# A change to a kernel

A Trainium2 kernel in Tile for eight cores. Each change is traced through the code before it is run; then its result is given, and at the end why.

## The inputs

From the reference program:

~~~python
D_MODEL = 1024
BATCH = 1
SEQ = 256
DEPTH = 1
CHUNK = 64
N_META = 16
EPS = 1e-6
DN_HEADS = 8
DN_HEAD_DIM = 128
DN_QK = DN_HEADS * DN_HEAD_DIM
DN_V = DN_HEADS * DN_HEAD_DIM
CONV_WIDTH = 4
GLA_HEADS = 4
GLA_KEY_DIM = 128
GLA_VAL_DIM = 256
GLA_QK = GLA_HEADS * GLA_KEY_DIM
GLA_V = GLA_HEADS * GLA_VAL_DIM
GLA_RANK = 16
GLA_TAU = 16.0
N_GROUPS = 8
EXPERTS_PER_GROUP = 8
N_EXPERTS = N_GROUPS * EXPERTS_PER_GROUP
TOP_K = 2
D_EXPERT = 512
MOE_BLOCK = 256
IN_SPLITS = (DN_QK, DN_QK, DN_V, DN_V, DN_HEADS, DN_HEADS,
             GLA_QK, GLA_QK, GLA_V, GLA_V, GLA_RANK, D_MODEL, D_MODEL)
D_IN = sum(IN_SPLITS)
kernel_name = 'streaming_hybrid_deltanet_gla_hmoe'
_drawn_inputs = setup_float32
def setup_float32(seed: int = 0) -> dict:
    key = jax.random.key(0)
    ks = jax.random.split(key, 24)
    def nrm(k, shape, scale):
        return jax.random.normal(k, shape, jnp.float32) * scale
    def gain(k, shape):
        return 1.0 + 0.05 * jax.random.normal(k, shape, jnp.float32)
    dt = jnp.exp(jax.random.uniform(ks[5], (DEPTH, DN_HEADS), jnp.float32,
                                    minval=float(np.log(1e-3)), maxval=float(np.log(1e-1))))
    return {
        'x': nrm(ks[0], (BATCH, SEQ, D_MODEL), 1.0),
        'meta_tokens': nrm(ks[1], (N_META, D_MODEL), 1.0),
        'norm_mix': gain(ks[2], (DEPTH, D_MODEL)),
        'w_in': nrm(ks[3], (DEPTH, D_MODEL, D_IN), D_MODEL ** -0.5),
        'conv_dn': nrm(ks[4], (DEPTH, CONV_WIDTH, DN_QK * 2 + DN_V), CONV_WIDTH ** -0.5),
        'a_log': jnp.log(jax.random.uniform(ks[6], (DEPTH, DN_HEADS), jnp.float32, minval=1.0, maxval=16.0)),
        'dt_bias': dt + jnp.log(-jnp.expm1(-dt)),
        'norm_head_dn': gain(ks[7], (DEPTH, DN_HEAD_DIM)),
        'w_proj_dn': nrm(ks[8], (DEPTH, DN_V, D_MODEL), DN_V ** -0.5),
        'w_alpha': nrm(ks[9], (DEPTH, GLA_RANK, GLA_QK), GLA_RANK ** -0.5),
        'b_alpha': nrm(ks[10], (DEPTH, GLA_QK), 0.1),
        'norm_head_gla': gain(ks[11], (DEPTH, GLA_VAL_DIM)),
        'w_proj_gla': nrm(ks[12], (DEPTH, GLA_V, D_MODEL), GLA_V ** -0.5),
        'w_out': nrm(ks[13], (DEPTH, D_MODEL, D_MODEL), D_MODEL ** -0.5),
        'norm_ffn': gain(ks[14], (DEPTH, D_MODEL)),
        'w_group': nrm(ks[15], (DEPTH, D_MODEL, N_GROUPS), D_MODEL ** -0.5),
        'b_group': nrm(ks[16], (DEPTH, N_GROUPS), 0.01),
        'w_router': nrm(ks[17], (DEPTH, D_MODEL, N_EXPERTS), D_MODEL ** -0.5),
        'b_router': nrm(ks[18], (DEPTH, N_EXPERTS), 0.01),
        'w1': nrm(ks[19], (DEPTH, N_EXPERTS, D_MODEL, D_EXPERT), D_MODEL ** -0.5),
        'w3': nrm(ks[20], (DEPTH, N_EXPERTS, D_MODEL, D_EXPERT), D_MODEL ** -0.5),
        'w2': nrm(ks[21], (DEPTH, N_EXPERTS, D_EXPERT, D_MODEL), D_EXPERT ** -0.5),
        'norm_final': gain(ks[22], (D_MODEL,)),
    }
def setup_float32(seed=0):
    import zlib
    import numpy as np
    out = dict(_drawn_inputs(seed))
    spreads = {}
    factors = {'b_group': 5.026, 'b_router': 13.187, 'norm_head_gla': 2.69}
    for name, (base, spread) in spreads.items():
        noise = np.random.default_rng([zlib.crc32(name.encode()), seed]).standard_normal(out[name].shape)
        drawn = base * np.exp(spread * noise) if base else spread * noise
        out[name] = __import__('jax').numpy.asarray(drawn.astype(out[name].dtype))
    for name, factor in factors.items():
        out[name] = (out[name] * factor).astype(out[name].dtype)
    return out
def setup_inputs():
    return {k: jnp.asarray(v).astype(jnp.bfloat16) for k, v in setup_float32(0).items()}
~~~

## The kernel

This version passes the check below. Parts that the changes do not touch are left out, as marked.

~~~python
import numpy as np
from concourse import bass, mybir
F32 = mybir.dt.float32
BF = mybir.dt.bfloat16
HF = mybir.dt.float16
U32 = mybir.dt.uint32
I32 = mybir.dt.int32
AF = mybir.ActivationFunctionType
OP = mybir.AluOpType
AX = mybir.AxisListType
ALLC = ("core_a", "core_b", "hbm")
D = 1024
EPS = 1e-6
CAP = 64
GROUPS = [list(range(8))]
DUMP = None
# ... lines 17 to 33 left out
class Arena:
    def __init__(self, pool, size):
        self.pool, self.holes, self.held = pool, [(0, size)], {}
    def tile(self, shape, dt, name, top=False):
        n = mybir.dt.size(dt)
        for d in shape[1:]:
            n *= d
        n = -(-n // 32) * 32
        holes = list(enumerate(self.holes))
        for i, (o, sz) in holes[::-1] if top else holes:
            if sz >= n:
                if top:
                    self.holes[i:i + 1] = [(o, sz - n)] if sz > n else []
                    o = o + sz - n
                else:
                    self.holes[i:i + 1] = [(o + n, sz - n)] if sz > n else []
                t = self.pool.tile(shape, dt, name=name, offset=o)
                assert name not in self.held, name
                self.held[name] = (o, n)
                return t
        raise ValueError("arena full: %s %d %s" % (name, n, self.holes))
    def free(self, *names):
        for nm in names:
            self.holes.append(self.held.pop(nm))
        self.holes.sort()
        merged = []
        for o, n in self.holes:
            if merged and merged[-1][0] + merged[-1][1] == o:
                merged[-1] = (merged[-1][0], merged[-1][1] + n)
            else:
                merged.append((o, n))
        self.holes = merged
# ... lines 66 to 80 left out
def kernel(tc, ins, outs):
# ... lines 82 to 84 left out
    V, S, G, T = nc.vector, nc.scalar, nc.gpsimd, nc.tensor
    out = outs[0]
    sq = nc.sync
# ... lines 88 to 90 left out
    es = contextlib.ExitStack()
    with es:
        cp = es.enter_context(tc.tile_pool(name="const", bufs=1))
        ps = es.enter_context(tc.tile_pool(name="ps", bufs=7, space=bass.MemoryType.PSUM))
        psy = es.enter_context(tc.tile_pool(name="psy", bufs=1, space=bass.MemoryType.PSUM))
        mp = Arena(es.enter_context(tc.tile_pool(name="arena", bufs=1)), ARENA_BYTES)
        def bank(dt=F32):
            return ps.tile([128, 512 if dt == F32 else 1024], dt, tag="b", name="bk")
        def nosync(inst, *after):
            for a in after:
                tc.add_manual_dep(inst.ins, a.ins.name, mybir.DependencyInfo(mybir.DependencyClass.NoSync, mybir.DependencyReason.DATA), reason="issue order")
            return inst
# ... lines 103 to 107 left out
        S.dma_start(out=x_m[:], in_=ins["meta_tokens"][:, :])
        rwa = cp.tile([20, 128], BF, name="rwa")
        S.dma_start(out=rwa[0:8, :], in_=ins["norm_mix"][0, :].rearrange("(k p) -> k p", p=128))
# ... lines 111 to 114 left out
        G.dma_start(out=cb[:].rearrange("p a b -> p (a b)"), in_=ctab[:, :])
        Cb = {n: cb[:, k, :] for k, n in enumerate(cnames)}
        pid = nc.sync.partition_id()
        gpid = nc.gpsimd.partition_id()
# ... lines 119 to 121 left out
        def paced(dma, depth):
            if len(flight) >= depth:
                tc.add_manual_dep(dma.ins, flight[-depth].ins.name, mybir.DependencyInfo(mybir.DependencyClass.Sync, mybir.DependencyReason.DATA), reason="pacing")
            flight.append(dma)
        def late(inst):
            return tc.keep_in_program_order(inst)
        def wload(name, off, n):
            w = mp.tile([128, 8, n], BF, name="w_" + name)
            paced(sq.dma_start(out=w[:], in_=ins["w_in"][0, :, bass.ds(off, n)].rearrange("(k p) c -> p k c", p=128)), 3)
# ... lines 131 to 142 left out
        w_pd = mp.tile([128, 8, 128], BF, name="w_pd")
        paced(sq.dma_start(out=w_pd[:], in_=ins["w_proj_dn"][0].rearrange("(k p) c -> p k c", p=128)), 3)
        w_pg = mp.tile([128, 8, 128], BF, name="w_pg")
        paced(sq.dma_start(out=w_pg[:], in_=ins["w_proj_gla"][0].rearrange("(k p) c -> p k c", p=128)), 3)
        w_o = mp.tile([128, 8, 128], BF, name="w_o")
        paced(sq.dma_start(out=w_o[:], in_=ins["w_out"][0].rearrange("(k p) c -> p k c", p=128)), 3)
        x_s = mp.tile([128, 2, 128], BF, name="x_s")
        V.tensor_copy(x_s[:], x_t[:, :, bass.ds(vpid * 128, 128)])
        w_ab = mp.tile([128, 8, 2], BF, name="w_ab")
        w_al = cp.tile([16, 128], BF, name="w_al")
        rwb = cp.tile([12, 128], BF, name="rwb")
        ald = cp.tile([128, 2], BF, name="ald")
# ... lines 155 to 162 stand in the diff
            for s in range(3):
                G.dma_start(out=rwa[8 + 4 * s:12 + 4 * s, :], in_=ins["conv_dn"][0, :, bass.ds(s * 1024 + gpid * 128, 128)])
            G.dma_start(out=w_ab[:, :, 0:1], in_=ins["w_in"][0, :, bass.ds(4096 + gpid, 1)].rearrange("(k p) c -> p k c", p=128))
            G.dma_start(out=w_ab[:, :, 1:2], in_=ins["w_in"][0, :, bass.ds(4104 + gpid, 1)].rearrange("(k p) c -> p k c", p=128))
            G.dma_start(out=ald[:, 0:1], in_=ins["a_log"][:, :].partition_broadcast(128).rearrange("p a b -> p (a b)"))
            G.dma_start(out=ald[:, 1:2], in_=ins["dt_bias"][:, :].partition_broadcast(128).rearrange("p a b -> p (a b)"))
            G.dma_start(out=w_lr[:], in_=ins["w_in"][0, :, 7184:7200].rearrange("(k p) c -> p k c", p=128))
            G.dma_start(out=w_al[:], in_=ins["w_alpha"][0])
            G.dma_start(out=rwb[0:8, :], in_=ins["norm_ffn"][0, :].rearrange("(k p) -> k p", p=128))
            G.dma_start(out=rwb[8:9, :], in_=ins["norm_head_dn"][0:1, :])
            G.dma_start(out=rwb[9:10, :], in_=ins["norm_head_gla"][0:1, :])
            G.dma_start(out=rwb[10:11, :], in_=ins["b_alpha"][0:1, :])
            G.dma_start(out=rwb[11:12, :], in_=ins["norm_ffn"][0:1, bass.ds(gpid * 128, 128)])
            G.dma_start(out=w_r[:, 0:8], in_=ins["w_group"][0])
# ... lines 177 to 183 stand in the diff
        we = {}
        def stream(limit=24, reserve=0, after=None):
            while todo and len(we) < limit and mp.room(8192 + reserve):
                nm, e = todo.pop(0)
                w = mp.tile([128, 8, 512] if nm != "w2" else [128, 4, D], BF, name="%s_%d" % (nm, e), top=True)
                src = ins[nm][0, e].rearrange("(k p) f -> p k f", p=128)
                if (nm, e) == ("w2", 7):
                    dma = sq.dma_start(out=w[:, 0:2], in_=src[:, 0:2])
                    nosync(dma, flight[-1])
                    paced(dma, 2)
                    dma = sq.dma_start(out=w[:, 2:4], in_=src[:, 2:4])
                else:
                    dma = sq.dma_start(out=w[:], in_=src)
# ... lines 197 to 199 left out
                if flight:
                    nosync(dma, flight[-1])
                paced(dma, 2)
                we[nm, e] = w
        stream(10)
        epsc = cp.tile([128, 1], F32, name="epsc")
        V.memset(epsc[:], EPS)
        onesb = cp.tile([128, 128], BF, name="onesb")
        V.memset(onesb[:], 1.0)
        onesf = cp.tile([128, 128], F32, name="onesf")
        V.memset(onesf[:], 1.0)
        idb = Cb["id"]
        idh = cp.tile([128, 128], HF, name="idh")
        V.tensor_copy(idh[:], idb)
        C = {}
        for n in ("id", "ui", "pair"):
            C[n] = cp.tile([128, 128], F32, name="f_" + n)
            V.tensor_copy(C[n][:], Cb[n])
            C[n] = C[n][:]
        lm = cp.tile([128, 7, 128], BF, name="lm")
        usb = cp.tile([128, 128], BF, name="usb")
        V.tensor_scalar(usb[:], Cb["lev"], 0.0, None, OP.is_ge)
        seg = cp.tile([128, L], F32, name="seg")
# ... lines 223 to 227 left out
        iof = cp.tile([128, 64], F32, name="iof")
        G.iota(iof[:], [[1, 64]], base=0, channel_multiplier=0, allow_small_or_imprecise_dtypes=True)
        slot = cp.tile([128, 8], F32, name="slot")
# ... lines 231 to 233 left out
        def exp_(o, i, **kw):
            return S.activation(o, i, AF.Exp, **kw)
# ... lines 236 to 241 left out
        def rsqrt_(o, i, scale, n=128):
            S.activation(o, i, AF.Ln, scale=scale, bias=epsc[:n, :])
            return exp_(o, o, scale=-0.5)
        XT = [x_m[:, :], x_t[:, 0, :], x_t[:, 1, :]]
        junk = cp.tile([128, D], BF, name="junk")
# ... lines 247 to 270 left out
        ENG = mybir.EngineType
        ms = tc.manual_schedule(engines={ENG.PE, ENG.Activation, ENG.DVE, ENG.Pool})
# ... lines 273 to 281 left out
        for nm in "kqv":
# ... lines 283 to 436 left out
        colb = cp.tile([128, 12], F32, name="colb")
        V.tensor_copy(colb[:], tp[:, 0:12])
        DC = {}
        def level_a(lv):
            st_ = {"lv": lv, "ts": [t for t in (1, 2, 0) if 1 << lv < NN[t]], "nd": {}, "p": {}}
            for t in st_["ts"]:
                n = NN[t]
                st_["nd"][t] = mp.tile([n, 2, n], HF, name="D%d_%d" % (t, lv))
                st_["p"][t] = bank(HF if lv == 0 else F32)
                if lv == 0:
                    T.transpose(st_["p"][t][0:n, 0:n], ams[t, 0], idh[0:n, 0:n])
# ... lines 448 to 450 left out
        def level_b(st_):
            lv = st_["lv"]
            st_["Q"] = {}
            for t in st_["ts"]:
                n = NN[t]
                if lv == 0:
                    V.tensor_tensor(st_["nd"][t][0:n, 1, :], idb[0:n, 0:n], ams[t, 0], OP.subtract)
                else:
                    q = mp.tile([n, n], HF, name="Q%d_%d" % (t, lv))
                    S.copy(q[0:n, 0:n], st_["p"][t][0:n, 0:n])
                    st_["Q"][t] = q
        def level_c(st_):
            lv = st_["lv"]
            for t in st_["ts"]:
                n = NN[t]
                nd = st_["nd"][t]
                if lv == 0:
                    V.tensor_tensor(nd[0:n, 0, :], idb[0:n, 0:n], st_["p"][t][0:n, 0:n], OP.subtract)
                else:
                    dc, q = DC[t], st_["Q"][t]
                    p1 = bank()
                    T.matmul(p1[0:n, 0:n], dc[0:n, 1, :], q[0:n, 0:n], start=True, stop=True)
                    if 2 << lv >= n:
                        V.tensor_tensor(nd[0:n, 0, :], dc[0:n, 0, :], p1[0:n, 0:n], OP.subtract)
                    else:
# ... lines 476 to 481 stand in the diff
        pgq = projT(W["gq"], lo=16)
        level_c(lv)
        qnT = ft("qnT", L, HF)
# ... lines 485 to 490 stand in the diff
        zst[0][0]()
        lv = level_a(1)
        S.activation(lab[:], pla[:, 0:L], AF.Abs, bias=colb[:, 10:11])
        level_b(lv)
        V.tensor_scalar(la[:], pla[:, 0:L], colb[:, 10:11], None, OP.add)
        pgk = projT(W["gk"])
        exp_(lab[:], lab[:], scale=-1.0)
        level_c(lv)
        ln1p_(lab[:], lab[:])
# ... lines 500 to 507 left out
        V.scalar_tensor_tensor(la[:], la[:], 0.0, lab[:], OP.min, OP.subtract)
# ... lines 509 to 512 left out
        V.tensor_tensor_scan(bb[:], seg[:], la[:], 0.0, OP.mult, OP.add)
# ... lines 514 to 523 left out
        G.tensor_tensor(dm[:], b4, b4[:, :, 31:32].to_broadcast([128, 4, 64]), OP.subtract)
        dl = ft("dl")
        V.tensor_scalar(dl[:, 0:16], bb[:, 0:16], bb[:, 15:16], None, OP.subtract)
        V.tensor_tensor(dl[:, 16:L].rearrange("p (c j) -> p c j", j=64), b4, b4[:, :, 63:64].to_broadcast([128, 4, 64]), OP.subtract)
# ... lines 528 to 570 left out
        def dn_ops(t, e):
            n = NN[t]
            if e is S:
                S.activation(kb_tok[t][0:n, :], tpn[t][0:n, 0:128], AF.Copy, scale=bec[0:n, t:t + 1])
                S.activation(kd_tok[t][0:n, :], tpn[t][0:n, 0:128], AF.Copy, scale=eld[0:n, t:t + 1])
                S.activation(vb[t][0:n, :], tpn[t][0:n, 128:256], AF.Copy, scale=beta[0:n, t:t + 1])
# ... lines 577 to 587 left out
        T.transpose(tp[0:16, 0:128], kdT[:, 0:16], idh[:])
        T.transpose(tp[:, 128:256], kdT[:, 16:144], idh[:])
        T.transpose(tp[:, 256:384], kdT[:, 144:272], idh[:])
# ... lines 591 to 600 left out
        exp_(Eb[:], gcb[:])
        S.copy(gv[:, 1, :], pgv[1][:, 0:256])
        for t in (1, 2):
            pqk[t] = bank()
            T.matmul(pqk[t][:, 0:128], knT[:, OFF[t]:OFF[t] + 128], qnT[:, OFF[t]:OFF[t] + 128], start=True, stop=True)
        level_c(lv)
        Dtb = {t: DC[t][0:NN[t], 0, :] for t in range(3)}
        dn_ops(2, V)
        for t in (1, 2):
            dT[t] = ft("dT%d" % t, 128)
            V.tensor_scalar(dT[t][:], gcb[:, OFF[t]:OFF[t] + 128], gcc[:, t:t + 1], 0.0, OP.subtract, OP.min)
            exp_(dT[t][:], dT[t][:])
# ... lines 613 to 618 stand in the diff
        for c in range(4):
            sf[c], sb[c] = ft("sf%d" % c, 256), ft("sfb%d" % c, 256, BF)
        nwT = {}
        pw = {}
        for t in (1, 2):
            pw[t] = bank()
            T.matmul(pw[t][:, 0:128], kb_tok[t][:], Dtb[t], start=True, stop=True)
        pv0 = bank()
        T.matmul(pv0[0:16, 0:128], Dtb[0], vb[0][0:16, :], start=True, stop=True)
        ps0 = bank()
        T.matmul(ps0[:, 0:256], kd_m[:], gvm[:], start=True, stop=True)
        for t in (1, 2):
            nwT[t] = ft("nwT%d" % t, 128, HF)
            S.activation(nwT[t][:], pw[t][:, 0:128], AF.Copy, scale=-1.0)
# ... lines 633 to 639 left out
        Sn0, Snb0, Snb1 = ft("Sn0", 128), ft("Snb0", 128, BF), ft("Snb1", 128, BF)
# ... lines 641 to 656 left out
        V.scalar_tensor_tensor(Snb1[:], Sn0[:], Eb[:, e:e + 1], pS1[:, 0:128], OP.mult, OP.add)
# ... lines 658 to 690 left out
        pat = {}
        for t in range(2):
            pat[t] = bank()
            T.matmul(pat[t][:, 0:128], ke[:, t * 128:(t + 1) * 128], qe[:, t * 128:(t + 1) * 128], start=True, stop=True)
        at = {}
        for t in range(2):
            at[t] = ft("at%d" % t, 128, HF)
            V.tensor_tensor(at[t][:], pat[t][:, 0:128], Cb["gm"], OP.mult)
# ... lines 699 to 705 left out
        oT = mp.tile([128, 2, 256], HF, name="oT")
# ... lines 707 to 709 left out
        for t, do in ((0, do1), (1, do2)):
            od = ft("od%d" % t, 128, HF)
            V.scalar_tensor_tensor(od[:], do[:], dn_s[t + 1][:, 1:2], szr[:, t, 0, :], OP.mult, OP.mult)
            T.transpose(tpo[:, t * 128:(t + 1) * 128], od[:], idh[:])
        for t in range(2):
            og = ft("og%d" % t, 128, HF)
            V.scalar_tensor_tensor(og[:], pog[t][:, bass.ds(own, 128)], g_s[t][:, 1:2], szr[:, t, 1, :], OP.mult, OP.mult)
            T.transpose(tpg[:, t * 128:(t + 1) * 128], og[:], idh[:])
        S.activation(oT[:, 0, :], tpo[:, 0:256], AF.Copy, scale=colb[:, 8:9])
        o_last = V.tensor_scalar(oT[:, 1, :], tpg[:, 0:256], colb[:, 9:10], None, OP.mult)
        if DUMP:
            DUMP("oT", oT[:])
        sig = {}
        pgt_ = {}
        for nm in ("gd", "gg"):
            pgt_[nm] = projT(W[nm], lo=16)
            sig[nm] = ft("sig" + nm, 256)
        for a_, b_ in zip(sig_steps(sig["gd"][:], pgt_["gd"][:, 0:256]), sig_steps(sig["gg"][:], pgt_["gg"][:, 0:256])):
# ... lines 728 to 734 stand in the diff
        for t in range(2):
            T.transpose(tp[:, t * 128:(t + 1) * 128], x_s[:, t, :], idb[:])
# ... lines 737 to 747 stand in the diff
            if gate is not None:
                prev = T.matmul(pw_[:, 0:8], onesb[:], gate, start=True, stop=True)
            for _ in range(n):
                m = T.matmul(pw_[:], onesb[:], lm[:, 0:4, :], start=True, stop=True)
# ... lines 752 to 759 stand in the diff
        pg = bank()
        for k in range(8):
            T.matmul(pd[:, 0:256], w_pd[:, k, :], G1[:, k, 0:256], start=(k == 0), stop=(k == 7))
        for k in range(8):
            T.matmul(pg[:, 0:256], w_pg[:, k, :], G1[:, k, 256:512], start=(k == 0), stop=(k == 7))
        m1 = mp.tile([128, 256], F32, name="m1")
        V.tensor_tensor(m1[:], pd[:, 0:256], sig["gd"][:], OP.mult)
        m2 = mp.tile([128, 256], F32, name="m2")
        V.tensor_tensor(m2[:], pg[:, 0:256], sig["gg"][:], OP.mult)
        mg = mp.tile([128, 256], HF, name="mg")
# ... lines 770 to 782 stand in the diff
        V.tensor_tensor(hsT[:], p[:, 0:256], xsT[:], OP.add)
        p = bank()
# ... lines 785 to 940 stand in the diff
                for nm in ("w1", "w3", "w2"):
# ... lines 942 to 1031 stand in the diff
                moe(2)
                with tc.If(nblk > 3 * CAP):
                    moe(3)
~~~

## The check

Each version is built for the chip and then run in the instruction-level simulator with its race detector on. The run must end, and the outputs must be finite and agree with the reference within bounds. A version can fail by a data race, a semaphore race, a deadlock, NaN or inf, wrong values, a read of memory that it has not written, or a refusal by the build. The simulator fills memory that was never written with NaN and refuses most reads of bytes that still belong to an earlier tile. Tile gives a tile its slot at its first write; tiles of one tag take their slots in the order in which the code first writes them, while other ready work may be reordered; a deadlock over slots is found when the kernel is built. The race detector takes semaphore waits and drains, with what follows from them, as order. Queue order serves between TensorE's matmuls and transposes, except in the row-tile case below; on another engine it does not order a compute instruction's write after an earlier compute instruction's read, whatever the distance. It also counts as data races, when nothing orders them, two engines on one PSUM bank and 32-partition quadrant, reads included; two matmuls from different row tiles of one tiling mode into one bank and quadrant; and two Pool instructions in which different Q7 cores both read or both write the same 16 partitions, the cores being counted from each operand's start partition. A wait on an engine's compute instruction covers its earlier compute instructions. Most reads of SBUF or PSUM bytes last written under another tensor's name are refused, padding included.

## Change 1, to the kernel above

~~~diff
--- before.py
+++ after.py
@@ -155,8 +155,8 @@
         w_r = cp.tile([128, 72], BF, name="w_r")
         b_r = cp.tile([128, 72], BF, name="b_r")
         g_fin = cp.tile([128, 512], BF, name="g_fin")
-        pidoh = cp.tile([128, 8], F32, name="pidoh")
-        eye8 = nc.inline_tensor(np.eye(8, dtype=np.float32), name="eye8")
+        pidc = cp.tile([128, 1], F32, name="pidc")
+        ranks = nc.inline_tensor(np.arange(8, dtype=np.float32)[:, None], name="ranks")
         w_lr = mp.tile([128, 8, 16], BF, name="w_lr")
         W["lr"] = w_lr
         with nc.allow_non_contiguous_dma(reason="small vectors"):
@@ -177,7 +177,7 @@
             G.dma_start(out=w_r[:, 8:72], in_=ins["w_router"][0])
             G.dma_start(out=b_r[:, 0:8], in_=ins["b_group"][0, :].partition_broadcast(128))
             G.dma_start(out=b_r[:, 8:72], in_=ins["b_router"][0, :].partition_broadcast(128))
-            G.dma_start(out=pidoh[:], in_=eye8[bass.ds(gpid, 1), :].rearrange("a b -> (a b)").partition_broadcast(128))
+            G.dma_start(out=pidc[:], in_=ranks[bass.ds(gpid, 1), :].rearrange("a b -> (a b)").partition_broadcast(128))
             G.dma_start(out=g_fin[0:64, :], in_=ins["norm_final"][0:512].partition_broadcast(64))
             G.dma_start(out=g_fin[64:128, :], in_=ins["norm_final"][512:1024].partition_broadcast(64))
         todo = [(nm, e) for e in range(8) for nm in ("w1", "w3", "w2")]
@@ -476,6 +476,17 @@
                         T.matmul(p1[0:n, n:2 * n], q[0:n, 0:n], dc[0:n, 1, :], start=True, stop=True)
                         V.tensor_tensor(nd[0:n], dc[0:n], p1[0:n, 0:2 * n].rearrange("p (a b) -> p a b", a=2), OP.subtract)
             DC.update(st_["nd"])
+        class Gather:
+            def __init__(self, *dst):
+                self.dst = dst
+                self.es = contextlib.ExitStack()
+                self.cc = self.es.enter_context(tc.collective(replica_groups=GROUPS, shared_outs=list(dst), sems=len(dst)))
+            def send(self, *srcs):
+                pat = srcs[-1]
+                incs = [self.cc.remote_dma_broadcast_einops(d, s_, remote_sem=r, repeat=pat) for d, s_, r in zip(self.dst, srcs, self.cc.sems)]
+                for d, r, inc in zip(self.dst, self.cc.sems, incs):
+                    self.cc.wait_inc(r, inc, acquire=[d])
+                self.es.close()
         lv = level_a(0)
         level_b(lv)
         zevac(1)
@@ -485,6 +496,7 @@
         V.scalar_tensor_tensor(qnT[:], sil["q"][:], 128.0 ** -0.5, ri["q"][:], OP.mult, OP.mult)
         conv("v")
         mp.free(*[a + b for a in ("xc", "y", "sg", "sil", "sqq", "ri", "w_") for b in "kq"], "w_v", "x_t", "x_m", "xn", "gb0", "gb1", "gb2", "de0", "de1", "de2")
+        G1 = mp.tile([128, 8, 512], HF, name="G1")
         pla = bank()
         T.matmul(pla[:, 0:L], w_al[:], lrT[:], start=True, stop=True)
         la, lab, bb = ft("la"), ft("lab"), ft("bb")
@@ -613,6 +625,7 @@
             G.tensor_tensor(dT[t][:], dT[t][:], Cb["ui"], OP.mult)
         qdT = ft("qdT", L, HF)
         G.tensor_tensor(qdT[:], qnT[:], Eb[:], OP.mult)
+        ag1 = Gather(G1[:])
         exp_(eq[:], dmf, scale=1.0 / 16)
         exp_(ek[:], dmf, scale=-1.0 / 16)
         sb, sf = {}, {}
@@ -728,7 +741,7 @@
             a_()
             b_()
         ms.__exit__(None, None, None)
-        keep = ("oT", "siggd", "siggg", "w_pd", "w_pg", "w_o", "x_s")
+        keep = ("oT", "G1", "siggd", "siggg", "w_pd", "w_pg", "w_o", "x_s")
         mp.free(*[n for n in mp.held if n not in keep and n[:3] not in ("w1_", "w2_", "w3_")])
         tp = bank(BF)
         xsT = mp.tile([128, 256], F32, name="xsT")
@@ -737,11 +750,6 @@
         V.tensor_copy(xsT[:], tp[:, 0:256])
         gw = cp.tile([128, 72], F32, name="gw")
         V.tensor_scalar(gw[:], w_r[:], colb[:, 11:12], None, OP.mult)
-        def allgather(dst, src, pat):
-            with tc.collective(replica_groups=GROUPS, shared_outs=[dst], sems=1) as cc:
-                (recv,) = cc.sems
-                inc = cc.remote_dma_broadcast_einops(dst, src, remote_sem=recv, repeat=pat)
-                cc.wait_inc(recv, inc, acquire=[dst])
         def keep_warm(n, gate=None):
             pw_ = bank()
             prev = None
@@ -752,8 +760,7 @@
                 if prev is not None:
                     nosync(m, prev)
                 prev = m
-        G1 = mp.tile([128, 8, 512], HF, name="G1")
-        allgather(G1[:], oT[:].rearrange("p a b -> p (a b)"), "R p f -> S p R f")
+        ag1.send(oT[:].rearrange("p a b -> p (a b)"), "R p f -> S p R f")
         stream(len(we) + 2, after=o_last)
         keep_warm(10)
         pd = bank()
@@ -770,13 +777,13 @@
         mg_i = V.tensor_tensor(mg[:], m1[:], m2[:], OP.add)
         mp.free("G1", "oT", "siggd", "siggg", "m1", "m2", "w_pd", "w_pg")
         G2 = mp.tile([128, 8, 256], HF, name="G2")
-        allgather(G2[:], mg[:], "R p f -> S p R f")
+        Gather(G2[:]).send(mg[:], "R p f -> S p R f")
         stream(len(we) + 1, after=mg_i)
-        pay = mp.tile([128, 274], F32, name="pay")
-        payh = pay[:, 0:128].bitcast(HF)
-        hs = mp.tile([128, 2, 128], F32, name="hs")
+        pay = mp.tile([128, 404], HF, name="pay")
         hsT = mp.tile([128, 256], F32, name="hsT")
         keep_warm(7)
+        ms = tc.manual_schedule(engines={ENG.PE, ENG.Activation, ENG.DVE})
+        ms.__enter__()
         p = bank()
         for k in range(8):
             T.matmul(p[:, 0:256], w_o[:, k, :], G2[:, k, :], start=(k == 0), stop=(k == 7))
@@ -785,156 +792,137 @@
         for t in range(2):
             for k in range(8):
                 T.matmul(p[:, t * 128:(t + 1) * 128], G2[:, k, t * 128:(t + 1) * 128], w_o[:, k, :], start=(k == 0), stop=(k == 7))
-        lg = pay[:, 128:274].rearrange("p (t c) -> p t c", t=2)
         prt = bank()
         for t in range(2):
             T.matmul(prt[:, t * 72:(t + 1) * 72], hsT[:, t * 128:(t + 1) * 128], gw[:], start=True, stop=True)
-        V.tensor_tensor(hs[:].rearrange("p t c -> p (t c)"), p[:, 0:256], x_s[:].rearrange("p t c -> p (t c)"), OP.add)
-        V.tensor_copy(lg[:, :, 0:72], prt[:, 0:144].rearrange("p (t c) -> p t c", t=2))
-        for t in range(2):
-            S.activation(junk[:, 0:128], hs[:, t, :], AF.Square, accum_out=lg[:, t, 72:73])
-        pay_i = V.tensor_copy(payh, hs[:].rearrange("p t c -> p (t c)"))
-        mp.free("G2", "w_o", "x_s", "hs", "hsT", "xsT")
-        G3 = mp.tile([128, 8, 274], F32, name="G3")
+        V.tensor_tensor(pay[:, 0:256], p[:, 0:256], x_s[:].rearrange("p t c -> p (t c)"), OP.add)
+        for t in range(2):
+            S.activation(junk[:, 0:128], pay[:, t * 128:(t + 1) * 128], AF.Square, accum_out=pay[:, 400 + 2 * t:402 + 2 * t].bitcast(F32))
+        pay_i = V.tensor_copy(pay[:, 256:400], prt[:, 0:144])
+        mp.free("G2", "w_o", "x_s", "hsT", "xsT")
+        G3 = mp.tile([128, 8, 404], HF, name="G3")
         keep_warm(6)
-        allgather(G3[:], pay[:], "R p f -> S p R f")
+        Gather(G3[:]).send(pay[:], "R p f -> S p R f")
         stream(24, 50000, after=pay_i)
-        h2 = G3[:, :, 0:128].bitcast(HF).rearrange("p r (t c) -> p r t c", t=2)
-        Lg = mp.tile([128, 146], F32, name="Lg")
-        V.tensor_reduce(Lg[:], G3[:, :, 128:274].rearrange("p r c -> p c r"), AX.X, OP.add)
-        Lg3 = Lg[:].rearrange("p (t c) -> p t c", t=2)
-        if DUMP:
-            DUMP("Lg", Lg[:])
-        rs = mp.tile([128, 2], F32, name="rs")
-        rsqrt_(rs[:], Lg3[:, :, 72], 1.0 / D)
-        lo = mp.tile([128, 2, 72], F32, name="lo")
-        hn = mp.tile([128, 8, 2, 128], HF, name="hn")
-        mx = mp.tile([128, 2, 8], F32, name="mx")
-        mi = mp.tile([128, 2, 8], U32, name="mi")
-        jk8 = mp.tile([128, 8], F32, name="jk8")
-        gsum = mp.tile([128, 2], F32, name="gsum")
-        nm_ = mp.tile([128, 2], F32, name="nm_")
-        gi = mp.tile([128, 2], F32, name="gi")
-        oh = mp.tile([128, 2, 8], F32, name="oh")
-        for t in range(2):
-            V.scalar_tensor_tensor(lo[:, t, :], Lg3[:, t, 0:72], rs[:, t:t + 1], b_r[:], OP.mult, OP.add)
-            S.activation(hn[:, :, t, :], h2[:, :, t, :], AF.Copy, scale=rs[:, t:t + 1])
+        h2 = G3[:, :, 0:256].rearrange("p r (t c) -> p r t c", t=2)
+        def st2(name, shape=(), dt=F32):
+            return mp.tile([128, 2] + list(shape), dt, name=name)
+        def per8(a):
+            return a.unsqueeze(2).to_broadcast([128, 2, 8])
+        def iof8(n=8):
+            return iof[:, 0:n].unsqueeze(1).to_broadcast([128, 2, n])
+        plg = bank()
+        for r in range(8):
+            T.matmul(plg[:, 0:144], idh[:], G3[:, r, 256:400], start=(r == 0), stop=(r == 7))
+        plg3 = plg[:, 0:144].rearrange("p (t c) -> p t c", t=2)
+        ssr, rs = st2("ssr"), st2("rs")
+        V.tensor_reduce(ssr[:], G3[:, :, 400:404].bitcast(F32).rearrange("p r t -> p t r"), AX.X, OP.add)
+        rsqrt_(rs[:], ssr[:], 1.0 / D)
+        lo = st2("lo", [72])
+        mx, mi = st2("mx", [8]), st2("mi", [8], U32)
+        gi, oh, nm_, mine, mr = st2("gi"), st2("oh", [8], BF), st2("nm_"), st2("mine"), st2("mr")
+        for t in range(2):
+            V.scalar_tensor_tensor(lo[:, t, 0:8], plg3[:, t, 0:8], rs[:, t:t + 1], b_r[:, 0:8], OP.mult, OP.add)
+        for t in range(2):
             V.max(mx[:, t, :], lo[:, t, 0:8])
+        for t in range(2):
             V.max_index(mi[:, t, :], mx[:, t, :], lo[:, t, 0:8])
         V.tensor_copy(gi[:], mi[:, :, 0])
+        V.tensor_tensor(oh[:], iof8(), per8(gi[:]), OP.is_equal)
+        p = bank()
+        T.matmul(p[:, 0:8], usb[:], oh[:, 0, :], start=True, stop=True)
+        T.matmul(p[:, 8:16], usb[:], oh[:, 1, :], start=True, stop=False)
+        T.matmul(p[:, 8:16], onesb[:], oh[:, 0, :], start=False, stop=True)
+        p2 = bank()
+        T.matmul(p2[:, 0:8], onesb[:], oh[:, 0, :], start=True, stop=False)
+        T.matmul(p2[:, 0:8], onesb[:], oh[:, 1, :], start=False, stop=True)
+        V.tensor_scalar(mine[:], gi[:], pidc[:], None, OP.is_equal)
+        V.tensor_tensor(mr[:], mine[:], rs[:], OP.mult)
         V.tensor_scalar(nm_[:], mx[:, :, 0], -1.0, None, OP.mult)
-        for t in range(2):
-            V.tensor_scalar(oh[:, t, :], iof[:, 0:8], gi[:, t:t + 1], None, OP.is_equal)
-            rexp0 = exp_(jk8[:], lo[:, t, 0:8], bias=nm_[:, t:t + 1], accum_out=gsum[:, t:t + 1])
-        gw_ = mp.tile([128, 2], F32, name="gw_")
-        V.reciprocal(gw_[:], gsum[:])
-        em = mp.tile([128, 2, 8, 8], F32, name="em")
-        V.tensor_tensor(em[:], lo[:, :, 8:72].rearrange("p t (g e) -> p t g e", g=8),
-                        oh[:].unsqueeze(3).to_broadcast([128, 2, 8, 8]), OP.mult)
-        ei = mp.tile([128, 2, 8], F32, name="ei")
-        V.tensor_reduce(ei[:], em[:].rearrange("p t g e -> p t e g"), AX.X, OP.add)
-        mx2 = mp.tile([128, 2, 8], F32, name="mx2")
-        mi2 = mp.tile([128, 2, 8], U32, name="mi2")
-        for t in range(2):
-            V.max(mx2[:, t, :], ei[:, t, :])
-            V.max_index(mi2[:, t, :], mx2[:, t, :], ei[:, t, :])
-        ti = mp.tile([128, 2, 2], F32, name="ti")
-        V.tensor_copy(ti[:], mi2[:, :, 0:2])
-        dv = mp.tile([128, 2], F32, name="dv")
-        V.tensor_tensor(dv[:], mx2[:, :, 1], mx2[:, :, 0], OP.subtract)
-        rexp = [exp_(dv[:], dv[:])]
-        g12 = mp.tile([128, 2, 2], F32, name="g12")
-        V.tensor_scalar(g12[:, :, 0], dv[:], 1.0, None, OP.add)
-        V.reciprocal(g12[:, :, 0], g12[:, :, 0])
-        V.tensor_tensor(g12[:, :, 0], g12[:, :, 0], gw_[:], OP.mult)
-        V.tensor_tensor(g12[:, :, 1], g12[:, :, 0], dv[:], OP.mult)
-        gt = mp.tile([128, 2, 8], F32, name="gt")
-        gt2 = mp.tile([128, 2, 8], F32, name="gt2")
-        for t in range(2):
-            V.tensor_scalar(gt[:, t, :], iof[:, 0:8], ti[:, t, 0:1], g12[:, t, 0:1], OP.is_equal, OP.mult)
-            V.tensor_scalar(gt2[:, t, :], iof[:, 0:8], ti[:, t, 1:2], g12[:, t, 1:2], OP.is_equal, OP.mult)
-        V.tensor_tensor(gt[:], gt[:], gt2[:], OP.add)
-        ohb = mp.tile([128, 2, 8], BF, name="ohb")
-        V.tensor_copy(ohb[:], oh[:])
-        p = bank()
-        T.matmul(p[:, 0:8], usb[:], ohb[:, 0, :], start=True, stop=True)
-        T.matmul(p[:, 8:16], usb[:], ohb[:, 1, :], start=True, stop=False)
-        T.matmul(p[:, 8:16], onesb[:], ohb[:, 0, :], start=False, stop=True)
-        p2 = bank()
-        T.matmul(p2[:, 0:8], onesb[:], ohb[:, 0, :], start=True, stop=False)
-        T.matmul(p2[:, 0:8], onesb[:], ohb[:, 1, :], start=False, stop=True)
-        keep_warm(6, ohb[:, 0, :])
+        keep_warm(2)
+        cu, sl = st2("cu", [8]), st2("sl")
+        V.tensor_tensor(cu[:], p[:, 0:16].rearrange("p (t g) -> p t g", t=2), oh[:], OP.mult)
+        V.tensor_reduce(sl[:], cu[:], AX.X, OP.add)
         cnt = mp.tile([128, 1], F32, name="cnt")
-        V.tensor_reduce(cnt[:], p2[:, 0:8], AX.X, OP.max)
         cnti = mp.tile([128, 1], I32, name="cnti")
-        V.tensor_copy(cnti[:], cnt[:])
-        cu = mp.tile([128, 2, 8], F32, name="cu")
-        V.tensor_tensor(cu[:], p[:, 0:16].rearrange("p (t g) -> p t g", t=2), oh[:], OP.mult)
-        sl = mp.tile([128, 2], F32, name="sl")
-        V.tensor_reduce(sl[:], cu[:], AX.X, OP.add)
-        V.tensor_tensor(cu[:], oh[:], pidoh[:].unsqueeze(1).to_broadcast([128, 2, 8]), OP.mult)
-        mine = mp.tile([128, 2], F32, name="mine")
-        V.tensor_reduce(mine[:], cu[:], AX.X, OP.add)
-        key = mp.tile([128, 2], F32, name="key")
-        V.scalar_tensor_tensor(key[:], sl[:], 1.0, mine[:], OP.add, OP.mult)
-        V.tensor_scalar(key[:], key[:], -1.0, None, OP.add)
-        if DUMP:
-            DUMP("gt", gt[:])
-            DUMP("key", key[:])
-            DUMP("gi", gi[:])
-        gth = mp.tile([128, 2, 8], HF, name="gth")
-        V.tensor_copy(gth[:], gt[:])
-        nblk = nc.values_load(cnti[0:1, 0:1], min_val=0, max_val=256)
+        jk8, gsum, gw_ = mp.tile([128, 8], F32, name="jk8"), st2("gsum"), st2("gw_")
+        em, ei = st2("em", [8, 8]), st2("ei", [8])
+        mx2, mi2 = st2("mx2", [8]), st2("mi2", [8], U32)
+        ti, dv, g12 = st2("ti", [2]), st2("dv"), st2("g12", [2])
+        gt, gt2, gth = st2("gt", [8]), st2("gt2", [8]), st2("gth", [8], HF)
+        rexp = []
+        def gates_a():
+            for t in range(2):
+                V.scalar_tensor_tensor(lo[:, t, 8:72], plg3[:, t, 8:72], rs[:, t:t + 1], b_r[:, 8:72], OP.mult, OP.add)
+            V.tensor_tensor(em[:], lo[:, :, 8:72].rearrange("p t (g e) -> p t g e", g=8),
+                            oh[:].unsqueeze(3).to_broadcast([128, 2, 8, 8]), OP.mult)
+            V.tensor_reduce(ei[:], em[:].rearrange("p t g e -> p t e g"), AX.X, OP.add)
+            for t in range(2):
+                V.max(mx2[:, t, :], ei[:, t, :])
+            V.tensor_tensor(dv[:], mx2[:, :, 1], mx2[:, :, 0], OP.subtract)
+            for t in range(2):
+                exp_(jk8[:], lo[:, t, 0:8], bias=nm_[:, t:t + 1], accum_out=gsum[:, t:t + 1])
+            rexp.append(exp_(dv[:], dv[:]))
+        def gates_b():
+            for t in range(2):
+                V.max_index(mi2[:, t, :], mx2[:, t, :], ei[:, t, :])
+            V.tensor_copy(ti[:], mi2[:, :, 0:2])
+            V.reciprocal(gw_[:], gsum[:])
+            V.tensor_scalar(g12[:, :, 0], dv[:], 1.0, None, OP.add)
+            V.reciprocal(g12[:, :, 0], g12[:, :, 0])
+            V.tensor_tensor(g12[:, :, 0], g12[:, :, 0], gw_[:], OP.mult)
+            V.tensor_tensor(g12[:, :, 1], g12[:, :, 0], dv[:], OP.mult)
+            V.tensor_tensor(gt[:], iof8(), per8(ti[:, :, 0]), OP.is_equal)
+            V.tensor_tensor(gt2[:], iof8(), per8(ti[:, :, 1]), OP.is_equal)
+            V.tensor_tensor(gt[:], gt[:], per8(g12[:, :, 0]), OP.mult)
+            V.tensor_tensor(gt2[:], gt2[:], per8(g12[:, :, 1]), OP.mult)
+            V.tensor_tensor(gth[:], gt[:], gt2[:], OP.add)
+            V.tensor_reduce(cnt[:], p2[:, 0:8], AX.X, OP.max)
+            V.tensor_copy(cnti[:], cnt[:])
         ob = mp.tile([128, 2, D], BF, name="ob")
         RES = 16384
-        silus = []
         def moe(b):
             before = set(mp.held)
             X = "_b%d" % b
             def mt(shape, dt, name):
                 return mp.tile(shape, dt, name=name + X)
             if b:
-                kb_ = mt([128, 2], F32, "key")
-                V.tensor_scalar(kb_[:], key[:], -float(b * CAP), None, OP.add)
                 sb_ = mt([128, 2], F32, "slb")
                 V.tensor_scalar(sb_[:], sl[:], -float(b * CAP), None, OP.add)
             else:
-                kb_, sb_ = key, sl
+                sb_ = sl
+            selr = mt([128, 2, CAP], HF, "selr")
             sel = mt([128, 2, CAP], BF, "sel")
             for t in range(2):
-                V.tensor_scalar(sel[:, t, :], iof[:], kb_[:, t:t + 1], None, OP.is_equal)
-            p = bank()
-            for k in range(8):
-                for t in range(2):
-                    T.matmul(p[:, k * CAP:(k + 1) * CAP], hn[:, k, t, :], sel[:, t, :], start=(t == 0), stop=(t == 1))
+                V.tensor_scalar(selr[:, t, :], iof[:], sb_[:, t:t + 1], mr[:, t:t + 1], OP.is_equal, OP.mult)
             xg = mt([128, 8, CAP], HF, "xg")
-            V.tensor_tensor(xg[:], p[:].rearrange("p (k s) -> p k s", k=8), colb[:, 0:8].unsqueeze(2).to_broadcast([128, 8, CAP]), OP.mult)
-            p = bank()
+            px = {}
+            for h in range(2):
+                px[h] = bank()
+                for k in range(4):
+                    for t in range(2):
+                        T.matmul(px[h][:, k * CAP:(k + 1) * CAP], h2[:, h * 4 + k, t, :], selr[:, t, :], start=(t == 0), stop=(t == 1))
+            if b == 0:
+                gates_a()
+            for h in range(2):
+                V.tensor_tensor(xg[:, h * 4:(h + 1) * 4, :], px[h][:, 0:256].rearrange("p (k s) -> p k s", k=4),
+                                colb[:, h * 4:h * 4 + 4].unsqueeze(2).to_broadcast([128, 4, CAP]), OP.mult)
+            if b == 0:
+                gates_b()
             for t in range(2):
-                T.matmul(p[0:64, 0:8], sel[:, t, :], gth[:, t, :], start=(t == 0), stop=(t == 1))
-            gsl = mt([64, 8], F32, "gsl")
-            V.tensor_copy(gsl[:], p[0:64, 0:8])
+                V.tensor_scalar(sel[:, t, :], iof[:], sb_[:, t:t + 1], mine[:, t:t + 1], OP.is_equal, OP.mult)
             Y = psy.tile([128, 512], F32, tag="Y", name="Y")
-            for h in range(2):
-                for t in range(2):
-                    T.matmul(Y[h * 64:(h + 1) * 64, :], sel[:, t, :], h2[:, h * 4:(h + 1) * 4, t, :],
-                             start=(t == 0), stop=False)
             if b == 0:
                 stream(reserve=RES)
             v1 = mt([128, 2], F32, "v1")
-            V.tensor_scalar(v1[:], sb_[:], 0.0, None, OP.is_ge)
             v2 = mt([128, 2], F32, "v2")
-            V.tensor_scalar(v2[:], sb_[:], float(CAP), None, OP.is_lt)
-            V.tensor_tensor(v1[:], v1[:], v2[:], OP.mult)
             pos = mt([128, 2], F32, "pos")
-            V.scalar_tensor_tensor(pos[:], gi[:], float(CAP), sb_[:], OP.mult, OP.add)
-            V.scalar_tensor_tensor(pos[:], pos[:], 1.0, v1[:], OP.add, OP.mult)
-            V.tensor_scalar(pos[:], pos[:], -1.0, None, OP.add)
-            posb = mt([128, 2, 128], F32, "posb")
-            pT = mt([128, 2, 128], F32, "pT")
+            posb = mt([128, 2, 128], HF, "posb")
+            pT = mt([128, 256], F32, "pT")
             us = mt([128, 8, 256], BF, "us")
-            pre_si = nosync(S.preload_act_table_set("silu_and_others"), *rexp) if b == 0 else late(S.preload_act_table_set("silu_and_others"))
-            ph, hid = {}, {}
+            gsl = mt([64, 8], F32, "gsl")
+            late(S.preload_act_table_set("silu_and_others"))
+            ph, hid, hT_ = {}, {}, {}
             def load(e):
                 if b == 0:
                     return
@@ -942,90 +930,125 @@
                     w = mp.tile([128, 8, 512] if nm != "w2" else [128, 4, D], BF, name="%s_%d%s" % (nm, e, X), top=True)
                     sq.dma_start(out=w[:], in_=ins[nm][0, e].rearrange("(k p) f -> p k f", p=128))
                     we[nm, e] = w
-            def up(e):
-                ph[e] = bank()
-                for k in range(8):
+            def up(e, ks, lo_=0, hi=512):
+                for k in ks:
                     for a, nm in ((0, "w1"), (1, "w3")):
-                        T.matmul(ph[e][a * 64:(a + 1) * 64, :], xg[:, k, :], we[nm, e][:, k, :], start=(k == 0), stop=(k == 7))
-                si = mt([64, 512], F32, "si%d" % e)
-                silus.append(nosync(S.activation(si[:], ph[e][0:64, :], AF.Silu), pre_si))
-                hid[e] = mt([64, 512], BF, "hid%d" % e)
-                V.scalar_tensor_tensor(hid[e][:], si[:], gsl[:, e:e + 1], ph[e][64:128, :], OP.mult, OP.mult)
+                        T.matmul(ph[e][a * 64:(a + 1) * 64, lo_:hi], xg[:, k, :], we[nm, e][:, k, lo_:hi], start=(k == 0), stop=(k == 7))
+            def act(e, lo_=0, hi=512):
+                n = hi - lo_
+                si = mt([64, n], F32, "si%d_%d" % (e, lo_))
+                S.activation(si[:], ph[e][0:64, lo_:hi], AF.Silu)
+                hid[e, lo_] = mt([64, n], BF, "hid%d_%d" % (e, lo_))
+                V.scalar_tensor_tensor(hid[e, lo_][:], si[:], gsl[:, e:e + 1], ph[e][64:128, lo_:hi], OP.mult, OP.mult)
+            def turn(e, lo_=0, hi=512):
+                n = (hi - lo_) // 128
+                pt = bank(BF)
+                for f in range(n):
+                    T.transpose(pt[:, f * 64:(f + 1) * 64], hid[e, lo_][:, f * 128:(f + 1) * 128], idb[0:64, 0:64])
+                h_ = mt([128, n, CAP], BF, "hidT%d_%d" % (e, lo_))
+                V.tensor_copy(h_[:].rearrange("p f s -> p (f s)"), pt[:, 0:n * 64])
+                for f in range(n):
+                    hT_[e, lo_ // 128 + f] = h_[:, f, :]
+                mp.free("si%d_%d%s" % (e, lo_, X), "hid%d_%d%s" % (e, lo_, X))
             def down(e):
-                pt = bank(BF)
-                for f in range(4):
-                    T.transpose(pt[:, f * 64:(f + 1) * 64], hid[e][:, f * 128:(f + 1) * 128], idb[0:64, 0:64])
-                hT_ = mt([128, 4, CAP], BF, "hidT%d" % e)
-                V.tensor_copy(hT_[:].rearrange("p f s -> p (f s)"), pt[:, 0:256])
                 for f in range(4):
                     for h in range(2):
-                        T.matmul(Y[h * 64:(h + 1) * 64, :], hT_[:, f, :], we["w2", e][:, f, h * 512:(h + 1) * 512],
+                        T.matmul(Y[h * 64:(h + 1) * 64, :], hT_[e, f], we["w2", e][:, f, h * 512:(h + 1) * 512],
                                  start=False, stop=(e == 7 and f == 3))
                 sfx = "" if b == 0 else X
                 mp.free("w1_%d%s" % (e, sfx), "w3_%d%s" % (e, sfx), "w2_%d%s" % (e, sfx))
-                for nm in ("si", "hid", "hidT"):
-                    mp.free("%s%d%s" % (nm, e, X))
+                mp.free(*[n for n in mp.held if n.startswith("hidT%d_" % e)])
                 if b == 0:
                     stream(reserve=RES)
-            with tc.manual_schedule(engines={ENG.PE}):
-                load(0)
-                for e in range(8):
-                    if e < 7:
-                        load(e + 1)
-                    up(e)
-                    if 0 < e < 7:
-                        down(e - 1)
-                    if e == 6:
-                        down(6)
-                    if e == 2:
-                        pp = bank()
-                        for t in range(2):
-                            V.tensor_scalar(posb[:, t, :], onesf[:], pos[:, t:t + 1], None, OP.mult)
-                            T.matmul(pp[:, t * 128:(t + 1) * 128], posb[:, t, :], C["id"], start=True, stop=True)
-                        V.tensor_copy(pT[:].rearrange("p t c -> p (t c)"), pp[:, 0:256])
+            load(0)
+            for e in range(7):
+                load(e + 1)
+                ph[e] = bank()
+                up(e, range(0, 6))
+                if e:
+                    turn(e - 1)
+                up(e, range(6, 8))
+                if e == 0:
+                    pg_ = bank()
+                    for t in range(2):
+                        T.matmul(pg_[0:64, 0:8], sel[:, t, :], gth[:, t, :], start=(t == 0), stop=(t == 1))
+                    V.tensor_copy(gsl[:], pg_[0:64, 0:8])
+                act(e)
+                if e:
+                    down(e - 1)
+                else:
+                    for t in range(2):
+                        for h in range(2):
+                            T.matmul(Y[h * 64:(h + 1) * 64, :], sel[:, t, :], h2[:, h * 4:(h + 1) * 4, t, :], start=(t == 0), stop=False)
+                    V.tensor_scalar(v1[:], sb_[:], 0.0, None, OP.is_ge)
+                    V.tensor_scalar(v2[:], sb_[:], float(CAP), None, OP.is_lt)
+                    V.tensor_tensor(v1[:], v1[:], v2[:], OP.mult)
+                    V.scalar_tensor_tensor(pos[:], gi[:], float(CAP), sb_[:], OP.mult, OP.add)
+                    V.scalar_tensor_tensor(pos[:], pos[:], 1.0, v1[:], OP.add, OP.mult)
+                    V.tensor_scalar(pos[:], pos[:], -1.0, None, OP.add)
+                    for t in range(2):
+                        V.tensor_scalar(posb[:, t, :], onesf[:], pos[:, t:t + 1], None, OP.mult)
+                if e == 1:
+                    pp = bank()
+                    for t in range(2):
+                        T.matmul(pp[:, t * 128:(t + 1) * 128], posb[:, t, :], idh[:], start=True, stop=True)
+                    V.tensor_copy(pT[:], pp[:, 0:256])
+                if 2 <= e <= 5:
+                    for r in (2 * e - 4, 2 * e - 3):
+                        V.tensor_scalar(us[:, r, :], pT[:], slot[:, r:r + 1], None, OP.is_equal)
+            ph[7] = bank()
+            up(7, range(8), 0, 256)
+            act(7, 0, 256)
+            turn(6)
+            up(7, range(8), 256, 512)
+            act(7, 256, 512)
+            down(6)
+            turn(7, 0, 256)
+            turn(7, 256, 512)
+            down(7)
+            fo = mt([128, 512], HF, "fo")
+            sy = mt([128, 1], F32, "sy")
+            syh = mt([128, 2], BF, "syh")
+            G4 = mt([128, 8, 512], HF, "G4")
+            S4 = mt([128, 8, 2], BF, "S4")
+            ag4 = Gather(G4[:], S4[:])
+            V.tensor_tensor(fo[:], Y[:], g_fin[:], OP.mult)
+            S.activation(junk[:, 0:512], Y[:], AF.Square, accum_out=sy[:])
+            late(S.preload_act_table_set("natural_log_exp_and_others"))
+            V.tensor_copy(syh[:, 0:1], sy[:])
+            V.tensor_tensor(syh[:, 1:2], sy[:], syh[:, 0:1], OP.subtract)
+            ag4.send(fo[:], syh[:], "R p f -> S p R f")
+            keep_warm(12)
+            po = {}
+            for t in range(2):
+                for h in range(2):
+                    po[t, h] = bank()
+                for r in range(8):
+                    for h in range(2):
+                        T.matmul(po[t, h][:], us[h * 64:(h + 1) * 64, r, t * 128:(t + 1) * 128], G4[h * 64:(h + 1) * 64, r, :],
+                                 start=(r == 0), stop=(r == 7))
+                if t == 0:
+                    pr = bank()
+                    for t_ in range(2):
                         for r in range(8):
-                            V.tensor_scalar(us[:, r, :], pT[:].rearrange("p t c -> p (t c)"), slot[:, r:r + 1], None, OP.is_equal)
-                down(7)
-                fo = mt([128, 512], HF, "fo")
-                sy = mt([128, 1], F32, "sy")
-                syh = mt([128, 2], BF, "syh")
-                V.tensor_tensor(fo[:], Y[:], g_fin[:], OP.mult)
-                S.activation(junk[:, 0:512], Y[:], AF.Square, accum_out=sy[:])
-                late(S.preload_act_table_set("natural_log_exp_and_others"))
-                V.tensor_copy(syh[:, 0:1], sy[:])
-                V.tensor_tensor(syh[:, 1:2], sy[:], syh[:, 0:1], OP.subtract)
-                G4 = mt([128, 8, 512], HF, "G4")
-                S4 = mt([128, 8, 2], BF, "S4")
-                allgather(G4[:], fo[:], "R p f -> S p R f")
-                allgather(S4[:], syh[:], "R p f -> S p R f")
-                keep_warm(12)
-                po = {}
-                for t in range(2):
-                    for h in range(2):
-                        po[t, h] = bank()
-                        for r in range(8):
-                            T.matmul(po[t, h][:], us[h * 64:(h + 1) * 64, r, t * 128:(t + 1) * 128], G4[h * 64:(h + 1) * 64, r, :],
-                                     start=(r == 0), stop=(r == 7))
-                    if t == 0:
-                        pr = bank()
-                        for t_ in range(2):
-                            for r in range(8):
-                                T.matmul(pr[:, 2 * t_:2 * t_ + 2], us[:, r, t_ * 128:(t_ + 1) * 128], S4[:, r, :], start=(r == 0), stop=(r == 7))
-                        sst = mt([128, 2], F32, "sst")
-                        rst = mt([128, 2], F32, "rst")
-                        V.tensor_reduce(sst[:], pr[:, 0:4].rearrange("p (t c) -> p t c", t=2), AX.X, OP.add)
-                        rsqrt_(rst[:], sst[:], 1.0 / D)
-                    for h in range(2):
-                        o = ob[:, t, h * 512:(h + 1) * 512]
-                        if b:
-                            V.scalar_tensor_tensor(o, po[t, h][:], rst[:, t:t + 1], o, OP.mult, OP.add)
-                        elif h:
-                            S.activation(o, po[t, h][:], AF.Copy, scale=rst[:, t:t + 1])
-                        else:
-                            V.tensor_scalar(o, po[t, h][:], rst[:, t:t + 1], None, OP.mult)
-                        (S if h and b == 0 else sq).dma_start(out=out[0, t * 128:(t + 1) * 128, h * 512:(h + 1) * 512], in_=o)
+                            T.matmul(pr[:, 2 * t_:2 * t_ + 2], us[:, r, t_ * 128:(t_ + 1) * 128], S4[:, r, :], start=(r == 0), stop=(r == 7))
+                    sst = mt([128, 2], F32, "sst")
+                    rst = mt([128, 2], F32, "rst")
+                    V.tensor_reduce(sst[:], pr[:, 0:4].rearrange("p (t c) -> p t c", t=2), AX.X, OP.add)
+                    rsqrt_(rst[:], sst[:], 1.0 / D)
+                for h in range(2):
+                    o = ob[:, t, h * 512:(h + 1) * 512]
+                    if b:
+                        V.scalar_tensor_tensor(o, po[t, h][:], rst[:, t:t + 1], o, OP.mult, OP.add)
+                    elif h:
+                        S.activation(o, po[t, h][:], AF.Copy, scale=rst[:, t:t + 1])
+                    else:
+                        V.tensor_scalar(o, po[t, h][:], rst[:, t:t + 1], None, OP.mult)
+                    (S if h and b == 0 else sq).dma_start(out=out[0, t * 128:(t + 1) * 128, h * 512:(h + 1) * 512], in_=o)
             mp.free(*[n for n in mp.held if n not in before and n[:3] not in ("w1_", "w2_", "w3_")])
         moe(0)
+        ms.__exit__(None, None, None)
+        nblk = nc.values_load(cnti[0:1, 0:1], min_val=0, max_val=256)
         with tc.If(nblk > CAP):
             moe(1)
             with tc.If(nblk > 2 * CAP):
~~~

### Trace

1. The hunks, in order.
 - `pidoh` [128,8] becomes `pidc` [128,1], and `eye8` becomes `ranks` [8,1]. The Pool DMA changes with them.
 - `class Gather` replaces `allgather`. It opens the collective in `__init__` and sends, waits and closes in `send`, with one semaphore per destination.
 - `G1` (8 KiB per partition) is allocated before the GLA decay part. `ag1` opens after `qdT`, and `"G1"` joins `keep`.
 - `pay` becomes [128,404] HF: 256 hidden, 144 logits, two F32 squares. `G3` becomes [128,8,404] HF.
 - A second `manual_schedule` over PE, Activation and DVE runs from the `w_o` product through `moe(0)`.
 - Logits are summed on TensorE into `plg`. `hn` and `key` go; `mr` and `selr` are added. The gates split into `gates_a` and `gates_b`.
 - `moe` is reordered: `px` banks, `up`/`act`/`turn`/`down`, expert 7 in halves, `us` spread over e = 2..5, `po` interleaved.
 - `G4` and `S4` share one collective. `values_load` moves after `moe(0)`.

2. `pidc`. `ranks[bass.ds(gpid, 1), :]` is [1,1], flattens to [1], and broadcasts to [128,1], the shape of `pidc[:]`. Core r gets r as a float. `V.tensor_scalar(mine[:], gi[:], pidc[:], None, OP.is_equal)` compares with the group index, so `mine` equals the old sum of `oh` times `pidoh`. The pointer scalar is F32. Closed.

3. `Gather` arguments. For `ag1.send(oT, pat)`, `zip(self.dst, srcs, self.cc.sems)` stops at one destination, so the pattern string is never taken as a source. For `ag4.send(fo, syh, pat)` two destinations meet two sources and two semaphores. Could one wait be met by the other broadcast? No: each `wait_inc(r, inc, acquire=[d])` has its own `r`. `es.close()` follows both waits.

4. `ag1` opened early. Who holds G1's bytes then? `mp.tile` follows the `mp.free(...)` of the conv tiles, and their last uses precede it in program order. Nothing allocated later may overlap G1 while it is held, and `keep` contains `"G1"`, so the sweep after `ms.__exit__` leaves it. It is freed only after both `pd` and `pg` products. Peers' writes are tied to this core by the collective's `shared_outs`. The collective stays open across `ms.__exit__`; how the builder treats that crossing is not shown, and nothing printed makes it a fault. The arena total cannot be formed, since `ARENA_BYTES` and the mixer tiles are left out.

5. `pay` layout. Offset 400 halves is byte 800, and `pay[:, 400 + 2 * t:402 + 2 * t].bitcast(F32)` is one aligned word at bytes 800 and 804. The row is 808 bytes, 202 words, so `G3[:, :, 400:404].bitcast(F32)` is aligned on every rank. Columns 0:256, 256:400 and 400:404 are all written before the send; no unwritten half is broadcast. Square reads 0:256 after VectorE wrote it, a tracked dependency. `G3` is read as 0:256, 256:400 and 400:404, matching.

6. `plg`. Eight products `T.matmul(plg[:, 0:144], idh[:], G3[:, r, 256:400], ...)`, HF by HF: r = 0 starts, r = 3 adds, r = 7 stops. The result is the sum of the partial logits. Each partial is rounded to fp16, about 1e-4 at the magnitudes here. Could a routing choice flip? Only where two logits lie within a few 1e-4; with 256 tokens this is a small chance. The residual risk remains.

7. Selection. The old `key` was `sl` for own tokens and -1 elsewhere. `sel` is `(iof == sb_) * mine`, the same 0/1 matrix. `selr` multiplies by `mr = mine * rs`, so h2·selr replaces hn·sel. For block b > 0, `sb_ = sl - 64b` gives the same slots. Both pointer scalars are F32. Closed.

8. `px`. Half h=0 uses k 0..3, columns 0..255, with start at t = 0. A start for k = 1 clears bits for the bank but not the finished data of k = 0, as the Trainium skill's PSUM page states. `xg` halves take `colb[:, 0:4]` and `colb[:, 4:8]`. All of `xg` is written before `up(0)`.

9. Manual order and cycles. TensorE: `px`, `up(0)`, the `pg_` product, then `down`. VectorE: `selr`, `gates_a` up to `dv`, `xg`, `gates_b`, `sel`, later `gsl`. Activation: the three exps, silu preload, then Silu. Does any engine wait on something later in its own order? `gates_b` needs `gsum` and `dv` from exps whose inputs `lo`, `nm_` and VectorE's `dv` come earlier; `pg_` needs `sel` and `gth`, both earlier; `act(0)` needs `gsl`, written just before it. No cycle.

10. Bank slots: seven for tag "b". At the router `plg`, `p`, `p2` and one idle warm bank; in `moe(0)` `plg`, `p2`, `px[0]`, `px[1]`, five at most with another warm bank. `plg` ends in `gates_a` and `p2` in `gates_b`, before `pg_`'s reader. In the loop: `ph[e]`, `pt`, `pg_` or `pp`. At the end four `po` plus `pr` plus a warm bank is six. No slot deadlock.

11. Expert 7 in halves. `up(7, range(8), 256, 512)` writes the bank from which `act(7, 0, 256)` reads. Is that a bank conflict? Both are one tensor `ph[7]`, and Tile serialises same-bank accesses of two engines within a tensor. The second half's start clears bits only; the first sums are complete and already read. `turn(6)` lies between and uses its own bank.

12. `turn` and `down` names. `hT_[7, 0..1]` come from lo_ = 0 and `hT_[7, 2..3]` from 256, so `down(7)` finds four entries. `"si%d_%d%s"` equals the `mt` names. The `hidT` list is built before freeing. For e = 3, `turn(2)` lies between k = 5 and k = 6 of `up(3)`, in another bank, so the group is unharmed.

13. `Y`. Its start products run at e = 0, before `down(0)` at e = 1; h = 0 and h = 1 are different quadrants, so neither start clears the other. The stop is at e = 7, f = 3.

14. `pos` up to 511 or -1 is exact in HF, so `posb` through `idh` gives exact `pT` at e = 1; `us` rows 0..7 are written over e = 2 to 5, all before `po`.

15. `po` interleave. Row tiles 0 and 64 alternate, but `po[t, 0]` and `po[t, 1]` are separate bank tiles, as the two-row-tiles rule requires. Each bank sees one row tile.

16. Arena after the late `stream(reserve=RES)`: `us` 4096, `pT` 1024, `posb` 512, small tiles about 130, then si/hid/hidT for two experts at most 7168. That is about 12.9 KB against 16384. `G4` comes after the weights are freed.

17. Blocks b > 0 lose the manual order, but their dependencies are tracked, and a group over 64 of 256 tokens is unlikely. `cnti` is written in `gates_b`, before `values_load`.

18. Weighing. No certain fault was found. The riskiest new access is the second half of `ph[7]` in a bank still being read, closed by Tile's same-bank tracking; after it come the early-opened G1, guarded by `shared_outs` and `keep`, and the fp16 logits. The forecast is a pass.

Verdict before the run: it passes the check (chance of passing: 75 in 100).

### Result

The version produced NaN or inf.

~~~text
concourse.bass_interp.WorkerFailure: Worker process crashed during simulation: 2 (exit code 1), 3 (exit code 1), 4 (exit code 1), 5 (exit code 1)
Worker 2 raised bass_rust.NonfiniteError: pay_1066 has 7 nan elements, 0.0135365099009901%
(The other workers' errors are in this exception's `raised`, and on stderr.)
~~~

## Trying a fix

The message gives worker 2's error: `pay_1066` holds 7 NaN elements, 0.01353651 per cent. One tile of `[128, 404]` has 51712 elements, and 7 / 51712 is that percentage, so `pay` is judged in its declared type HF. The change made it HF and wrote two F32 squares per partition through `.bitcast(F32)` into columns 400:404. Their 256 low halves are arbitrary mantissa bits; about one in 32 has all five fp16 exponent bits set, so about 8 NaNs are expected. The squares themselves need not be wrong. The repair needs a finite container: as F32, an fp16 pair has an all-ones exponent only when its upper half is already inf or NaN. `G3` receives the same bytes and needs the same change. `fo` and `syh` hold values of their own types.

~~~diff
--- before.py
+++ after.py
@@ -780,5 +780,5 @@
         Gather(G2[:]).send(mg[:], "R p f -> S p R f")
         stream(len(we) + 1, after=mg_i)
-        pay = mp.tile([128, 404], HF, name="pay")
+        pay = mp.tile([128, 202], F32, name="pay")
         hsT = mp.tile([128, 256], F32, name="hsT")
         keep_warm(7)
@@ -796,14 +796,14 @@
         for t in range(2):
             T.matmul(prt[:, t * 72:(t + 1) * 72], hsT[:, t * 128:(t + 1) * 128], gw[:], start=True, stop=True)
-        V.tensor_tensor(pay[:, 0:256], p[:, 0:256], x_s[:].rearrange("p t c -> p (t c)"), OP.add)
-        for t in range(2):
-            S.activation(junk[:, 0:128], pay[:, t * 128:(t + 1) * 128], AF.Square, accum_out=pay[:, 400 + 2 * t:402 + 2 * t].bitcast(F32))
-        pay_i = V.tensor_copy(pay[:, 256:400], prt[:, 0:144])
+        V.tensor_tensor(pay[:, 0:128].bitcast(HF), p[:, 0:256], x_s[:].rearrange("p t c -> p (t c)"), OP.add)
+        for t in range(2):
+            S.activation(junk[:, 0:128], pay[:, t * 64:(t + 1) * 64].bitcast(HF), AF.Square, accum_out=pay[:, 200 + t:201 + t])
+        pay_i = V.tensor_copy(pay[:, 128:200].bitcast(HF), prt[:, 0:144])
         mp.free("G2", "w_o", "x_s", "hsT", "xsT")
-        G3 = mp.tile([128, 8, 404], HF, name="G3")
+        G3 = mp.tile([128, 8, 202], F32, name="G3")
         keep_warm(6)
         Gather(G3[:]).send(pay[:], "R p f -> S p R f")
         stream(24, 50000, after=pay_i)
-        h2 = G3[:, :, 0:256].rearrange("p r (t c) -> p r t c", t=2)
+        h2 = G3[:, :, 0:128].bitcast(HF).rearrange("p r (t c) -> p r t c", t=2)
         def st2(name, shape=(), dt=F32):
             return mp.tile([128, 2] + list(shape), dt, name=name)
@@ -814,8 +814,8 @@
         plg = bank()
         for r in range(8):
-            T.matmul(plg[:, 0:144], idh[:], G3[:, r, 256:400], start=(r == 0), stop=(r == 7))
+            T.matmul(plg[:, 0:144], idh[:], G3[:, r, 128:200].bitcast(HF), start=(r == 0), stop=(r == 7))
         plg3 = plg[:, 0:144].rearrange("p (t c) -> p t c", t=2)
         ssr, rs = st2("ssr"), st2("rs")
-        V.tensor_reduce(ssr[:], G3[:, :, 400:404].bitcast(F32).rearrange("p r t -> p t r"), AX.X, OP.add)
+        V.tensor_reduce(ssr[:], G3[:, :, 200:202].rearrange("p r t -> p t r"), AX.X, OP.add)
         rsqrt_(rs[:], ssr[:], 1.0 / D)
         lo = st2("lo", [72])
~~~

The broadcast now reads 202 F32 words: 128 of hidden pairs, 72 of logit pairs and 2 squares, all finite while the fp16 values are. Sizes stay 808 bytes for `pay` and 6464 for `G3`, so the arena is unchanged. The kernel before the change used the same F32 container with an HF view. The main risk is a second fault in the unrun code after this send: the manual order, the split expert 7 or the paired gather. Chance of passing: 77 in 100.

The patched version passed the check.

The pass confirms the type diagnosis and that the rest of the change runs clean. It only quiets the check: the words sent are the same, and no overlap or part of the change is given up. Whether `G3` needed its own change was not tested alone, and the patched version was not run on a chip. The pass does not show whether the arms for later blocks were taken. No other printed tile packs F32 into halves.

## Why change 1 failed

The message shows that the count was made over the whole tile as HF, although the squares were written and later read as F32. HF is both the declared type of `pay` and the type in which `send(pay[:], ...)` reads it, so the run does not tell which of the two decides. The message names no instruction; the test runs on reads, and of the printed reads only the send's takes the squares as HF. Before the change an F32 `pay` with `payh = pay[:, 0:128].bitcast(HF)` protected these lines.

On a chip the same-type send would carry these bits unchanged and the F32 reader would get its sums, so only the checker objects (not run there).

The trace in hindsight. Step 5 went wrong. It checked alignment, coverage and the reader's columns, and closed on "no unwritten half is broadcast". It assumed that bytes written through one type are judged by that type. The old kernel's F32 `pay` with a half view was the visible contrast.

Step 17 called more than 64 tokens in a group "unlikely" without showing it. The message has nothing to do with that, and the pass of the patched version does not settle it. Step 18 ranked the second half of `ph[7]`, the early G1 and the fp16 logits as the risks. The patched version keeps all three and passes; the F32 sums packed into the fp16 `pay` were missing from the list.

To carry over. When a change packs F32 values into a tile declared fp16, ask what the finiteness check sees in each half under the type of the view through which the tile is read or sent. The opposite packing, finite fp16 pairs viewed in an F32 tile, cannot make a nonfinite word.
